# A change to a kernel

A Trainium2 kernel in raw Bass. Each change is traced through the code before it is run; then its result is given, and at the end why.

## The inputs

From the reference program:

~~~python
D_MODEL = 1024
BATCH = 1
SEQ = 1024
DEPTH = 2
DEC_BATCH = 8
DEC_SEQ = 4
PAST_LEN = 256
PAGE_SIZE = 128
N_A_LAYERS = DEPTH // 2
N_B_LAYERS = DEPTH - N_A_LAYERS
D_RNN = D_MODEL
N_LRU_BLOCKS = 8
LRU_BLOCK = D_RNN // N_LRU_BLOCKS
LRU_C = 8.0
CONV_A_WIDTH = 4
N_HEADS = 16
HEAD_DIM = D_MODEL // N_HEADS
D_FF = 3 * D_MODEL
CONV_F_WIDTH = 3
Q_BLOCK = 128
FORGET_BIAS_OFFSET = 3.0
RMS_EPS = 1e-6
kernel_name = "yoco_hawk_fox_convffn_step"
~~~

The reference program's inputs, by name, type and shape:

~~~text
x_prompt: float32 [1, 1024, 1024]
x_sample: float32 [8, 4, 1024]
cache_k: float32 [20, 128, 16, 64]
cache_v: float32 [20, 128, 16, 64]
cache_logf: float32 [20, 128, 16]
state_lru_h: float32 [1, 8, 1024]
state_lru_conv: float32 [1, 8, 3, 1024]
state_ffn_conv: float32 [2, 8, 2, 3072]
page_table: int32 [8, 2]
norm_a_g: float32 [1, 1024]
w_a_in: float32 [1, 1024, 2048]
conv_a_w: float32 [1, 4, 1024]
conv_a_b: float32 [1, 1024]
w_a_gate: float32 [1, 8, 128, 256]
b_a_gate: float32 [1, 8, 256]
lru_lambda: float32 [1, 1024]
w_a_out: float32 [1, 1024, 1024]
norm_f_g: float32 [2, 1024]
w_f_in: float32 [2, 1024, 6144]
conv_f_w: float32 [2, 3, 3072]
conv_f_b: float32 [2, 3072]
w_f_out: float32 [2, 3072, 1024]
norm_kv_g: float32 [1024]
w_kv: float32 [1024, 2064]
b_forget: float32 [16]
norm_b_g: float32 [1, 1024]
w_q: float32 [1, 1024, 1024]
w_o: float32 [1, 1024, 1024]
norm_out_g: float32 [1024]
~~~

## The kernel

This version passes the check below. Parts that the changes do not touch are left out, as marked.

~~~python
from contextlib import ExitStack
import numpy as np
import concourse.bass as bass
from concourse import mybir
F32 = mybir.dt.float32
F32R = mybir.dt.float32r
BF16 = mybir.dt.bfloat16
I32 = mybir.dt.int32
ALU = mybir.AluOpType
ACT = mybir.ActivationFunctionType
P = 128
D = 1024
KT = D // P
# ... lines 14 to 16 left out
T = SEQ + NS
# ... lines 18 to 20 left out
NHP = NH // 2
# ... lines 22 to 25 left out
FSTEPS = DF // P // FT
FJ = 2 * FT + KT
NQB = SEQ // P
# ... lines 29 to 35 left out
UNITS = 1 + 2 * NQB
# ... lines 37 to 41 left out
J_FG = J_F0 + FSTEPS * FJ
J_QKV = J_FG + 1
J_O = J_QKV + 3 * NHP
EARLY = 5
HK = KT // 2
J_LATE = J_O + EARLY
J_F1 = J_LATE + KT
J_END = J_F1 + FSTEPS * FJ
BLOCKS = [7, 6, 1, 0, 5, 4, 3, 2]
UNIT_OF = [None] + [(h, i) for h in range(2) for i in BLOCKS]
HI_SLOTS = [1, 6, 13]
LO_SLOTS = [2, 7, 14]
# ... lines 54 to 62 stand in the diff
def hybrid_step_kernel(nc, ins, outs):
    ctx = ExitStack()
    with ctx:
        base = (nc.sbuf_base + 31) // 32 * 32
        end = [base]
        def at(name, shape, dt, offset):
            return nc.alloc_sbuf_tensor_at(name, shape, dt, offset=offset)
        def region(floats):
            o = end[0]
# ... lines 72 to 74 left out
        def sem(name):
            return ctx.enter_context(nc.semaphore(name))
        o_x7 = end[0] + 4 * (KT - 1) * T
        X = at("X", [P, KT, T], F32, region(KT * T))
        o_x = region(2 * KT * T)
        end_x = o_x + 8 * KT * T
        XH = at("XH", [P, KT, T], F32R, o_x)
        XL = at("XL", [P, KT, T], F32R, o_x + 4 * KT * T)
# ... lines 83 to 150 left out
        YO = at("YO", [P, HK, 2, T], F32R, o_y)
        VV = at("VV", [P, NQB, 4, HD], F32R, o); o += 8 * SEQ
        SB = at("SB", [P, 2, SEQ], F32, o); o += 8 * SEQ
        o_p = o
        PTH = [at("PTH", [P, NQB, 2, P], F32R, o_p), at("PTH_odd", [P, NQB // 2, 2, P], F32R, o_u)]
        PTL = [at("PTL", [P, NQB, 2, P], F32R, o_p + 8 * SEQ),
               at("PTL_odd", [P, NQB // 2, 2, P], F32R, o_u + 4 * SEQ)]
# ... lines 158 to 181 left out
        nmax = at("nmax", [P, UNITS], F32, o_t)
        lsum = at("lsum", [P, UNITS], F32, o_t + 4 * 32)
        linv = at("linv", [P, UNITS], F32, o_t + 4 * 64)
# ... lines 185 to 196 left out
        def yo(k, part):
            return XL[:, 2 * k + part, :] if k < HK else YO[:, YO_HOME[k], part, :]
        def residual(d):
            return RES[:, d, :]
        def o_weights(J):
            if J < J_LATE:
                return ins["wo"][KT - EARLY + J - J_O][:, 0:HK * P]
            if J < J_LATE + KT - EARLY:
                return ins["wo"][J - J_LATE]
            return ins["wo"][J - J_LATE][:, HK * P:KT * P]
# ... lines 207 to 217 left out
        def bias_of(c, v):
            if v == 0:
                return DM
            if v <= NQB:
                return NF
            return NF_last if c == NHP - 1 else WR[:, (J_QKV + 3 * c + 5) % 2, :]
        def dec_home(c):
            return X[0:2 * NS, c if c > NHP - 4 else KT - 2, 0:P]
        def out_double(d, hp):
            h, i = UNIT_OF[2 * d + 2]
            return X[HALF[h], hp, P * i:P * (i + 2)]
        gain_ld, ones_ld, const_ld, gw_ld = sem("gain_ld"), sem("ones_ld"), sem("const_ld"), sem("gw_ld")
        x_ld = [sem(f"x_ld{n}") for n in range(KT)]
        raw_ld = [sem("raw_ld0"), sem("raw_ld1")]
        w_gained, w_hi, w_ready = sem("w_gained"), sem("w_hi"), sem("w_ready")
        job_done, acc_read = sem("job_done"), sem("acc_read")
# ... lines 234 to 253 left out
        nf_ld, nf_odd, sel_ld, mask_ready = sem("nf_ld"), sem("nf_odd"), sem("sel_ld"), sem("mask_ready")
        logits_seen, probs_seen = sem("logits_seen"), sem("probs_seen")
        cc_ld = [sem(f"cc_ld{b}") for b in range(DB)]
        q_hi, q_lo, k_hi, k_lo, qd_done = sem("q_hi"), sem("q_lo"), sem("k_hi"), sem("k_lo"), sem("qd_done")
        v_t, v_hi, v_lo, vn_rd = sem("v_t"), sem("v_hi"), sem("v_lo"), sem("vn_rd")
        qk_done, s_read, e_done, rl_done = sem("qk_done"), sem("s_read"), sem("e_done"), sem("rl_done")
        p_norm, t_done, pt_hi, pt_lo = sem("p_norm"), sem("t_done"), sem("pt_hi"), sem("pt_lo")
        ptx_zero, zero_seen, dec_out, dec_t = sem("ptx_zero"), sem("zero_seen"), sem("dec_out"), sem("dec_t")
# ... lines 262 to 268 stand in the diff
        def wait(eng, s, v):
            if not isinstance(v, int) or v > 0:
                eng.wait_ge(s, v)
        def wait_apart(eng, s, v, seen):
            eng.wait_ge(s, v)
            if not isinstance(v, int):
                eng.sem_inc(seen, 1)
        def fixed(first, per, step):
            return (first + per * step, 0, 0) if isinstance(step, int) else (first, per, step)
        def shape_of(J):
            for f in (J_F0, J_F1):
                if f <= J < f + FSTEPS * FJ:
                    return (KT * P if (J - f) % FJ < 2 * FT else FT * P), False
            if J == J_FG:
                return KT * NH, True
            if J_O <= J < J_F1 and not J_LATE <= J < J_LATE + KT - EARLY:
                return HK * P, False
            return KT * P, J_QKV <= J < J_O
        def load_weights(sp, src, first, per=0, step=0):
            first, per, step = fixed(first, per, step)
            J, par, (n, _) = first + per * step, first % 2, shape_of(first)
            wait(sp, w_ready, J - 1)
            sp.dma_start(WR[:, par, 0:n], src).then_inc(raw_ld[par], 16)
        def gate_raw():
            return WR[:, J_FG % 2, 0:KT * NH].rearrange("p (k m) -> p k m", m=NH)
        def gate_rows(lo):
            w = WH[:, J_FG % 2, 0:KT * (GLO + NH)].rearrange("p (k m) -> p k m", m=GLO + NH)
            return w[:, :, lo:lo + NH]
        def hi_weights(act, first, per=0, step=0):
            first, per, step = fixed(first, per, step)
            if first >= J_END:
                return
            J, par, (n, gained) = first + per * step, first % 2, shape_of(first)
            if gained:
                act.wait_ge(w_gained, J - J_FG + 1)
            else:
                act.wait_ge(raw_ld[par], 16 * (first // 2 + 1 + per // 2 * step))
            wait(act, job_done, J - 1)
            if first == J_FG:
                nc.scalar.activation(gate_rows(0), gate_raw(), ACT.Copy).then_inc(w_hi, 1)
                return
            nc.scalar.activation(WH[:, par, 0:n], WR[:, par, 0:n], ACT.Copy).then_inc(w_hi, 1)
        def lo_weights(dve, first, per=0, step=0):
            first, per, step = fixed(first, per, step)
            if first >= J_END:
                return
            J, par, (n, _) = first + per * step, first % 2, shape_of(first)
            dve.wait_ge(w_hi, J + 1)
            if first == J_FG:
                nc.vector.tensor_tensor(gate_rows(GLO), gate_raw(), gate_rows(0).bitcast(F32),
                                        ALU.subtract).then_inc(w_ready, 1)
                return
            nc.vector.tensor_tensor(WL[:, par, 0:n], WR[:, par, 0:n], WH[:, par, 0:n].bitcast(F32),
                                    ALU.subtract).then_inc(w_ready, 1)
# ... lines 323 to 331 left out
        def job(pe, first, per, step, xh, xl, nk=KT, before_k=None, after_k=None, m=P, freed=None):
            J, par = first + per * step, first % 2
            pe.wait_ge(w_ready, J + 1)
            wait(pe, acc_read, J - 1)
            for k in range(nk):
# ... lines 337 to 339 left out
                if k == nk - 1:
                    mm.then_inc(job_done, 1)
# ... lines 342 to 347 left out
        def split_hi(act, p, d, ready, value, gain=None, split=True):
            act.wait_ge(ready, value)
            if split and gain is None:
                nc.scalar.activation(XH[:, d, :], X[:, d, :], ACT.Copy).then_inc(x_hi, 1)
            elif split:
                nc.scalar.activation(XH[:, d, :], X[:, d, :], ACT.Identity,
# ... lines 354 to 356 left out
            nc.scalar.activation(square_to(d), X[:, d, :], ACT.Square).then_inc(sq_done, 1)
        def split_lo(dve, p, d, gain=None):
            dve.wait_ge(x_hi, KT * p + d + 1)
            if gain is None:
                ins_ = nc.vector.tensor_tensor(XL[:, d, :], X[:, d, :], XH[:, d, :].bitcast(F32), ALU.subtract)
            else:
                ins_ = nc.vector.scalar_tensor_tensor(XL[:, d, :], X[:, d, :], gains[:, gain, d:d + 1],
                                                      XH[:, d, :].bitcast(F32), ALU.mult, ALU.subtract)
            ins_.then_inc(x_lo, 1)
        def add_square(pool, p, d):
# ... lines 367 to 369 left out
            nc.gpsimd.tensor_tensor(RS[:, :], RS[:, :], square_to(d), ALU.add).then_inc(sq_sum, 1)
# ... lines 371 to 409 left out
        def _(sp):
            for n in range(KT):
                sp.dma_start(X[:, n, :], ins["xT"][n]).then_inc(x_ld[n], 16)
                if n == 0:
                    sp.dma_start(gains[:, :, :], ins["gains"]).then_inc(gain_ld, 16)
                if n < 2:
                    load_weights(sp, ins["wa"][n], n)
# ... lines 417 to 424 left out
            for J in range(2, J_AOUT + 3):
                load_weights(sp, ins["wa"][J], J)
            for n in range(KT):
                sp.wait_ge(y_lo, n + 1)
                sp.dma_start(X[:, n, :], ins["xT"][n]).then_inc(x_ld[n], 16)
                if n >= 3:
                    load_weights(sp, ins["wa"][J_AOUT + n], J_AOUT + n)
# ... lines 432 to 437 left out
            def ffn(L, step):
                first, fs = (J_F0, J_F1)[L], L * FSTEPS + step
# ... lines 440 to 442 left out
                for j in range(2 * FT):
                    load_weights(sp, ins["wfi"][L, step, j], first + j, FJ, step)
                for d in range(KT):
                    load_weights(sp, ins["wfo"][L, step, d], first + 2 * FT + d, FJ, step)
                    if d == 1:
                        sp.wait_ge(f_rows, 2 * FT * (fs + 1))
                        sp.dma_start(outs["ffn_p"][L, step], fop[:, :, :]).then_inc(f_out, 16)
                        sp.dma_start(outs["ffn_s"][L, step], fos[:, :, :, :]).then_inc(f_out, 16)
            ffn(0, 0)
            for step in range(1, FSTEPS - 1):
                ffn(0, step)
# ... lines 454 to 460 stand in the diff
                              (maskF, "mask")):
                sp.dma_start(dst[:, :], ins[name]).then_inc(b_const, 16)
            load_weights(sp, ins["wqkv"][0, 2], J_QKV + 2)
            sp.wait_ge(const_ld, 64)
            page = [sp.value_load(ptab[0:1, j:j + 1], min_val=0, max_val=ins["clf"].shape[0] - 1)
                    for j in range(DB * NPG)]
            for b in range(DB):
                for g in range(NPG):
# ... lines 469 to 482 left out
            load_weights(sp, ins["wqkv"][1, 0], J_QKV + 3)
            sp.wait_ge(acc_read, J_QKV + 2)
# ... lines 485 to 493 left out
            def pair(c, t):
                hp, u0, last = c + 2 * t, UNITS * c + 2 * UNITS * t, c == NHP - 1
                if c == 0:
                    keys_twice(0, 0, 0)
                sp.wait_ge(acc_read, J_QKV + 3 * c + 3 + 6 * t)
                sp.dma_start(outs["v"][hp], VS[:, :]).then_inc(v_out, 16)
                wait(sp, s_read, u0)
                if c == 0:
                    sp.dma_start(NF[:, :], ins["nf"][0, :].partition_broadcast(P)).then_inc(nf_ld, 16)
                if not last:
                    load_weights(sp, ins["wqkv"][hp + 1, 1], J_QKV + 3 * c + 4, 6, t)
                else:
# ... lines 506 to 511 stand in the diff
                    sp.wait_ge(pv_done, PVS * c + 1 + 2 * PVS * t)
                    load_cache("ck", hp + 1)
                keys_twice(c, t, 1)
                if last:
                    sp.wait_ge(k_out, 16 * NHP)
                else:
                    sp.wait_ge(w_ready, J_QKV + 3 * c + 6 + 6 * t)
                sp.dma_start(bias_of(c, 1 + NQB)[:, 0:SEQ],
                             ins["nf"][2 * hp + 1, :].partition_broadcast(P)).then_inc(nf_odd, 16)
                if not last:
                    sp.wait_ge(s_read, u0 + 1 + NQB)
                    sp.dma_start(NF[:, :], ins["nf"][2 * hp + 2, :].partition_broadcast(P)).then_inc(nf_ld, 16)
                if c == NHP - 2:
                    load_weights(sp, o_weights(J_O), J_O)
                elif not last:
                    load_weights(sp, ins["wqkv"][hp + 2, 0], J_QKV + 3 * c + 6, 6, t)
                if not last:
                    sp.wait_ge(acc_read, J_QKV + 3 * c + 5 + 6 * t)
# ... lines 530 to 536 stand in the diff
            for step in range(1, FSTEPS - 1):
                ffn(1, step)
            ffn(1, FSTEPS - 1)
            for c, (a, b) in enumerate(YCHUNKS):
                for d in range(0, KT, 2):
                    sp.wait_ge(yo_done, KT * c + d + 2)
                    sp.dma_start(outs["y"][d:d + 2, :, a:b].rearrange("d p t -> p d t"),
                                 X[:, d:d + 2, a:b]).then_inc(y_out, 16)
            sp.wait_ge(y_out, 16 * len(YCHUNKS) * KT // 2)
# ... lines 546 to 550 left out
        def _(pool):
# ... lines 552 to 561 left out
            for n in range(KT):
                pool.wait_ge(acc_read, rec_job(n) + 1)
# ... lines 564 to 570 left out
            pool.wait_ge(job_done, J_F0)
# ... lines 572 to 579 left out
            for d in range(1, KT):
                if d >= KT - 2:
                    gain(J_FG + d - (KT - 2))
# ... lines 583 to 590 left out
            gain(J_QKV + 3)
            def pair(c, t):
                if c == 0:
                    pool.wait_ge(df_mm, 1)
                else:
                    wait_apart(pool, pv_done, PVS * c - 1 + 2 * PVS * t, zero_seen)
                for g in range(NPG):
                    nc.gpsimd.memset(PTX[g], 0.0).then_inc(ptx_zero, 1)
                for r in (4, 5, 6):
# ... lines 600 to 609 stand in the diff
        @block.scalar
        def _(act):
            act.wait_ge(a_pad, 1)
            nc.scalar.activation(rcol[:, 9:10], rcol[:, 10:11], ACT.Sqrt).then_inc(root_ready, 1)
            act.wait_ge(gain_ld, 16)
            for d in range(KT):
                act.wait_ge(x_ld[d], 16)
                nc.scalar.activation(YH[:, d, :], X[:, d, :], ACT.Identity,
                                     scale=gains[:, 0, d:d + 1]).then_inc(x_hi, 1)
                nc.scalar.activation(SQ[d], X[:, d, :], ACT.Square).then_inc(sq_done, 1)
                if d < 2:
                    hi_weights(act, d)
# ... lines 622 to 655 left out
            def coefficients(n, weights=None):
# ... lines 657 to 659 left out
                if weights is not None:
                    hi_weights(act, weights)
# ... lines 662 to 665 left out
            def branch(n):
                act.wait_ge(acc_read, branch_job(n) + 1)
# ... lines 668 to 670 left out
            def y_split_hi(n):
                if n < KT - 1:
                    act.wait_ge(x_free, n + 1)
                else:
                    act.wait_ge(job_done, J_AOUT)
                act.wait_ge(y_done, 2 * (n + 1))
                nc.scalar.activation(YH[:, n, :], X[:, n, :], ACT.Copy).then_inc(y_hi, 1)
            hi_weights(act, 2)
            hi_weights(act, 3)
# ... lines 680 to 684 left out
            hi_weights(act, branch_job(0) + 2)
            gate_sigmoids(1)
            hi_weights(act, rec_job(2) + 2)
            coefficients(0)
            branch(0)
            for n in range(1, KT - 1):
# ... lines 691 to 693 left out
                if n > 1:
                    hi_weights(act, rec_job(n + 1) + 2)
# ... lines 696 to 708 left out
            hi_weights(act, J_AOUT + 1)
# ... lines 710 to 712 left out
            for d in range(KT):
                hi_weights(act, J_AOUT + d + 2)
                split_hi(act, 1, d, acc_read, J_AOUT + d + 1, gain=1)
# ... lines 716 to 719 left out
            def ffn(L, step, last):
                first = (J_F0, J_F1)[L]
                act.wait_ge(f_par, 32 * (L * FSTEPS + step + 1))
                conv_rows(0)
                for j in range(FJ):
                    f = j // 2
                    F = L * FSTEPS * FT + f + FT * step
                    hi_weights(act, first + j + 2, FJ, step)
# ... lines 728 to 742 left out
                    elif last and j < FJ - 1 + (L == 0):
# ... lines 744 to 746 left out
                        split_hi(act, 2 + 2 * L, d, acc_read, first + j + 1 + FJ * step, split=(L == 0))
            def ffn_layer(L):
                act.wait_ge(job_done, (J_F0, J_F1)[L])
# ... lines 750 to 755 left out
            hi_weights(act, J_FG + 2)
# ... lines 757 to 760 left out
            hi_weights(act, J_FG + 3)
            hi_weights(act, J_FG + 4)
            def queries_hi(c, t, h):
                act.wait_ge(acc_read, J_QKV + 3 * c + 1 + 6 * t)
                if c > 0:
                    act.wait_ge(qk_done, UNITS * (c - 1) + 1 + (h + 1) * NQB + 2 * UNITS * t)
                nc.scalar.activation(QHL[h][HALF[h], :], QS[HALF[h], 0:SEQ], ACT.Copy).then_inc(q_hi, 1)
            def keys_hi(c, t, h):
                act.wait_ge(acc_read, J_QKV + 3 * c + 2 + 6 * t)
                if c > 0:
                    act.wait_ge(qk_done, UNITS * (c - 1) + 1 + (h + 1) * NQB + 2 * UNITS * t)
# ... lines 772 to 781 left out
            def pair(c, t):
                hp, u0 = c + 2 * t, UNITS * c + 2 * UNITS * t
                def jq(r):
                    return J_QKV + 3 * c + r, 6, t
                if c == 0:
                    queries_hi(0, 0, 0)
                    keys_hi(0, 0, 0)
                for v in range(UNITS + 3):
                    if v == 1:
# ... lines 791 to 798 stand in the diff
                        act.wait_ge(s_read, UNITS * NHP)
                        act.wait_ge(k_out, 16 * NHP)
                        o_split_hi(6)
                        hi_weights(act, J_LATE + 1)
                    if v == Q_SLOT and c < NHP - 1:
                        queries_hi(c + 1, t, 0)
                    if v == K_SLOT and c < NHP - 1:
                        keys_hi(c + 1, t, 0)
                    if v < UNITS:
# ... lines 808 to 830 left out
                    elif 2 <= v <= UNITS:
# ... lines 832 to 836 left out
                        act.wait_ge(pv_done, PVS * c + 1 + 2 * PVS * t)
                        nc.scalar.activation(dec_home(c), O_ps[0:2 * NS, 0:P], ACT.Copy).then_inc(dec_out, 1)
                    if v == 3:
                        act.wait_ge(dec_t, c + 1 + 2 * t)
                        for h in range(2):
                            o_d = O_ps[HALF[h], P:P + 2 * NS].rearrange("p (b h j) -> p b h j", h=2, j=DS)
                            last_ = nc.scalar.activation(X[HALF[h], hp, SEQ:T].rearrange("p (b j) -> p b j", j=DS),
                                                         o_d[:, :, h, :], ACT.Copy)
# ... lines 845 to 865 stand in the diff
            act.wait_ge(o_half, PVS * NHP)
            act.wait_ge(o_read, NQB * NHP)
            o_split_hi(KT - 1)
            for d in range(KT):
                hi_weights(act, J_LATE + d + 2)
                split_hi(act, 3, d, acc_read, J_LATE + d + 1, gain=4)
            root(act, 3)
            ffn_layer(1)
# ... lines 874 to 883 left out
            for c, (a, b) in enumerate(YCHUNKS):
                act.wait_ge(y_evicted, c + 1)
                act.wait_ge(sq_sum, 7 * 3 + 5)
                nc.scalar.activation(U[:, 1, a:b], X[:, KT - 1, a:b], ACT.Square).then_inc(y_squared, 1)
# ... lines 888 to 892 left out
        def _(pe):
# ... lines 894 to 924 left out
            k_step(KT - 1, 0, 0, YH, YL, KT).then_inc(job_done, 1)
# ... lines 926 to 933 left out
            k_step(KT - 1, 1, 1, YH, YL, KT).then_inc(job_done, 1)
            for J in range(2, J_AOUT):
                n = J // 2 - 1 if J == 2 else (J - 1) // 2
                last = J == J_AOUT - 1
# ... lines 938 to 941 left out
                job(pe, J, 0, 0, YH, YL, after_k=between, freed=x_free if last else None)
            for J in (J_AOUT, J_AOUT + 1):
                pe.wait_ge(w_ready, J + 1)
                pe.wait_ge(acc_read, J - 1)
# ... lines 946 to 950 left out
            for J in (J_AOUT, J_AOUT + 1):
                k_step(KT - 1, J % 2, J % 2, YH, YL, KT).then_inc(job_done, 1)
            for J in range(J_AOUT + 2, J_F0):
                job(pe, J, 0, 0, YH, YL)
            def ffn(L, step, head=False, tail=False):
                first = (J_F0, J_F1)[L]
                for j in range(2 * FT):
                    job(pe, first + j, FJ, step, XH, XL,
# ... lines 959 to 970 left out
            pe.wait_ge(w_ready, J_FG + 1)
            pe.wait_ge(acc_read, J_FG - 1)
            for k in range(KT):
                stream_ready(2)(k)
                w = WH[:, J_FG % 2, k * (GLO + NH):(k + 1) * (GLO + NH)]
                for y, part in ((XH, 0), (XL, 1)):
                    for ch in range(3):
                        mm = nc.tensor.matmul(psum[0:GLO + NH, ch, 0:CH], w, y[:, k, ch * CH:(ch + 1) * CH],
                                              start=(k == 0 and part == 0), stop=(k == KT - 1 and part == 1),
                                              skip_group_check=True)
            mm.then_inc(job_done, 1)
            mean_square(pe, 2)
            job(pe, J_QKV, 0, 0, XH, XL)
            job(pe, J_QKV + 1, 0, 0, XH, XL)
# ... lines 985 to 987 left out
            def decay_rows(k):
                if k != KT - 2:
                    return
                pe.wait_ge(acc_read, J_QKV + 2)
# ... lines 992 to 999 left out
            job(pe, J_QKV + 2, 0, 0, XH, XL, before_k=decay_rows)
            def pair(c, t):
                u0, last = UNITS * c + 2 * UNITS * t, c == NHP - 1
                steps = [(n, k) for n in range(3 * EARLY if last else len(CHUNKS)) for k in range(HK if last else KT)]
                def bank_free(n):
                    if n < 2:
                        pe.wait_ge(acc_read, J_QKV + 3 * (c + 1) + 6 * t)
                    elif n % 3 == 1:
                        pe.wait_ge(acc_read, J_QKV + 3 * (c + 1) + n // 3 + 6 * t)
                    else:
                        pe.wait_ge(qkv_rd, 6 * c + 2 * ((n - 2) // 3) + (n - 2) % 3 + 1 + 12 * t)
                def project():
                    n, k = steps.pop(0)
                    r, ch = (n // 3, n % 3) if last else CHUNKS[n]
                    nk = HK if last else KT
# ... lines 1015 to 1021 left out
                    if last and n == 0:
                        pe.wait_ge(o_lo, k + 1)
                    yh, yl = (yo(k, 0), yo(k, 1)) if last else (XH[:, k, :], XL[:, k, :])
                    for w, y, part in ((wh, yh, 0), (wh, yl, 1), (wl, yh, 2)):
                        mm = nc.tensor.matmul(A_ps[(c + n) % 2], w, y[:, ch * CH:(ch + 1) * CH],
                                              start=(k == 0 and part == 0), stop=(k == nk - 1 and part == 2),
                                              skip_group_check=True)
                    if k == nk - 1:
                        mm.then_inc(job_done if n % 3 == 2 else qkv_mm, 1)
                def values():
                    pe.wait_ge(acc_read, J_QKV + 3 * c + 3 + 6 * t)
                    wait(pe, pt_lo, (UNITS - 1) * (c + 2 * t))
                    for kb in range(NQB):
# ... lines 1035 to 1038 left out
                    wait(pe, o_read, NQB * c + 2 * NQB * t)
                    nc.tensor.transpose(O_ps[0:NS, 0:P], VS[:, SEQ:T], ident[:, :]).then_inc(v_t, 1)
                def logits(v):
# ... lines 1042 to 1060 left out
                    if v in (1, 1 + NQB):
# ... lines 1062 to 1065 left out
                    kll = KLL1_last if last and h == 1 else KLL[h]
# ... lines 1067 to 1073 left out
                def turn(v):
# ... lines 1075 to 1089 left out
                    else:
                        pe.wait_ge(pt_lo, (UNITS - 1) * c + other + 2 * (UNITS - 1) * t)
# ... lines 1092 to 1113 left out
                def product(d):
# ... lines 1115 to 1119 left out
                    elif c or d:
                        pe.wait_ge(o_read, NQB * c + d - 1 + 2 * NQB * t)
                    for y, part in ((pt_buf(PTH, c, d), 0), (pt_buf(PTL, c, d), 1)):
                        if part == 1:
                            pe.wait_ge(pt_lo, (UNITS - 1) * c + v + 2 * (UNITS - 1) * t)
# ... lines 1125 to 1132 left out
                for v in range(UNITS + 2):
                    if v < UNITS:
# ... lines 1135 to 1137 left out
                    for _ in range((LAST_STEPS if last else STEPS)[v]):
# ... lines 1139 to 1143 left out
                    if 1 <= v <= UNITS:
# ... lines 1145 to 1147 left out
            def o_step(d, k, chunks):
                J, k0 = J_LATE + d, 0 if d < KT - EARLY else HK
                pe.wait_ge(o_lo, k + 1)
                wh = WH[:, J % 2, (k - k0) * P:(k - k0 + 1) * P]
                wl = WL[:, J % 2, (k - k0) * P:(k - k0 + 1) * P]
                for w, y, part in ((wh, yo(k, 0), 0), (wh, yo(k, 1), 1), (wl, yo(k, 0), 2)):
                    for ch in chunks:
                        mm = nc.tensor.matmul(psum[:, 3 * (J % 2) + ch, 0:CH], w, y[:, ch * CH:(ch + 1) * CH],
                                              start=(k == k0 and part == 0), stop=(k == KT - 1 and part == 2),
                                              skip_group_check=True)
                if k == KT - 1:
                    mm.then_inc(job_done, 1)
            over_pairs(pair)
            pe.wait_ge(w_ready, J_LATE + 1)
            pe.wait_ge(s_read, UNITS * NHP)
            for k in range(KT - 1):
                o_step(0, k, (0, 1))
            pe.wait_ge(o_read, NQB * NHP)
# ... lines 1166 to 1168 left out
            for d in range(1, KT):
                pe.wait_ge(w_ready, J_LATE + d + 1)
                pe.wait_ge(acc_read, J_LATE + d - 1)
                for k in range(0 if d < KT - EARLY else HK, KT):
# ... lines 1173 to 1193 left out
            pe.wait_ge(acc_read, J - 1)
# ... lines 1195 to 1211 left out
        def _(dve):
            for d in range(KT):
                dve.wait_ge(x_hi, d + 1)
                nc.vector.scalar_tensor_tensor(YL[:, d, :], X[:, d, :], gains[:, 0, d:d + 1],
                                               YH[:, d, :].bitcast(F32), ALU.mult, ALU.subtract).then_inc(x_lo, 1)
                if d < 2:
                    lo_weights(dve, d)
                if d > 0:
                    dve.wait_ge(sq_done, d + 1)
                    wait(dve, sq_acc, d - 1)
                    nc.vector.tensor_tensor(SQ[0], SQ[0], SQ[d], ALU.add).then_inc(sq_acc, 1)
# ... lines 1223 to 1243 left out
            def rec_in(n):
                J, b = rec_job(n), n % 2
                dve.wait_ge(job_done, J + 1)
                if n >= 2:
                    dve.wait_ge(a_rows, 2 * (n - 1))
                scaled_in(dve, J % 2, RB[:, b, :], WA - 1, DS + WA - 1).then_inc(acc_read, 1)
                lo_weights(dve, J + 2)
            def conv(n):
# ... lines 1252 to 1258 left out
                dve.wait_ge(acc_read, rec_job(n) + 1)
                nc.vector.tensor_scalar(XC[:, b, 0:CW], RB[:, b, 3:RW], apar[:, n, 3:4], apar[:, n, 4:5],
                                        ALU.mult, ALU.add).then_inc(a_conv, 1)
                for s in (2, 1):
                    dve.wait_ge(a_conv, 3 * n + 3 - s)
                    nc.vector.scalar_tensor_tensor(XC[:, b, 0:CW], RB[:, b, s:s + CW], apar[:, n, s:s + 1],
                                                   XC[:, b, 0:CW], ALU.mult, ALU.add).then_inc(a_conv, 1)
                dve.wait_ge(a_conv, 3 * n + 3)
                nc.vector.scalar_tensor_tensor(XC[:, b, 0:SEQ], RB[:, b, 0:SEQ], apar[:, n, 0:1],
                                               XC[:, b, 0:SEQ], ALU.mult, ALU.add).then_inc(xc_done, 1)
                nc.vector.scalar_tensor_tensor(
# ... lines 1270 to 1272 left out
                    ALU.mult, ALU.add).then_inc(xc_done, 1)
# ... lines 1274 to 1277 left out
            def complement(n):
                dve.wait_ge(tanh_done, n + 1)
                dve.wait_ge(a0_done, n + 1)
                nc.vector.scalar_tensor_tensor(TM[:, n % 2, :], GR[:, n % 2, :], 1.0, TM[:, n % 2, :],
                                               ALU.add, ALU.mult).then_inc(m_done, 1)
# ... lines 1283 to 1290 left out
            def branch_in(n):
                J = branch_job(n)
                dve.wait_ge(job_done, J + 1)
                scaled(dve, J % 2, U[:, n % 2, :]).then_inc(acc_read, 1)
                lo_weights(dve, J + 2)
            def state(n):
# ... lines 1297 to 1304 left out
                nc.vector.tensor_tensor_scan(X[:, n, 0:SEQ], TM[:, b, 0:SEQ], GI[:, b, 0:SEQ], 0.0,
                                             ALU.mult, ALU.add).then_inc(scan_done, 1)
                own = [t[:, n, :, :].rearrange("p b r -> p (b r)") for t in (bS, aS)]
                nc.vector.tensor_tensor_scan(own[0], own[1], own[0], 0.0, ALU.mult, ALU.add).then_inc(hs_done, 1)
                dve.wait_ge(scan_done, n + 1)
                nc.vector.tensor_copy(hl[:, n, 0:1], X[:, n, SEQ - 1:SEQ]).then_inc(h_dec, 1)
                dve.wait_ge(hs_done, n + 1)
                nc.vector.tensor_copy(hl[:, n, 1:], bS[:, n, :, DS]).then_inc(h_dec, 1)
            def branch_y(n):
# ... lines 1314 to 1316 left out
                nc.vector.tensor_tensor(X[:, n, 0:SEQ], U[:, b, 0:SEQ], X[:, n, 0:SEQ], ALU.mult).then_inc(y_done, 1)
                nc.vector.tensor_tensor(X[:, n, SEQ:T].rearrange("p (b r) -> p b r", r=DS),
                                        U[:, b, SEQ:T].rearrange("p (b r) -> p b r", r=DS),
                                        bS[:, n, :, 1:], ALU.mult).then_inc(y_done, 1)
            def y_split_lo(n):
                dve.wait_ge(y_hi, n + 1)
                nc.vector.tensor_tensor(YL[:, n, :], X[:, n, :], YH[:, n, :].bitcast(F32),
# ... lines 1324 to 1361 left out
            for d in range(KT):
                J = J_AOUT + d
                dve.wait_ge(job_done, J + 1)
                dve.wait_ge(x_ld[d], 32)
                nc.vector.tensor_tensor(thirds(X[:, d, :]), acc(J % 2), thirds(X[:, d, :]),
                                        ALU.add).then_inc(acc_read, 1)
                lo_weights(dve, J + 2)
                split_lo(dve, 1, d, gain=1)
            inverse(dve, 1)
            def ffn(L, step, last):
                first = (J_F0, J_F1)[L]
                def y_add(d):
# ... lines 1374 to 1376 left out
                    nc.vector.tensor_tensor(RS[:, :], RS[:, :], square_to(d), ALU.add).then_inc(sq_sum, 1)
# ... lines 1378 to 1381 left out
                for j in range(FJ - (last and L == 1)):
                    J, slot, f = first + j + FJ * step, (first + j) % 2, j // 2
                    F = L * FSTEPS * FT + f + FT * step
                    dve.wait_ge(job_done, J + 1)
                    if j < 2 * FT and j % 2 == 0:
                        wait(dve, f_rows, 2 * F)
                        scaled_in(dve, slot, GB, WF - 1, DS + WF - 1).then_inc(acc_read, 1)
                        if f > 0:
                            hidden_lo(f - 1)
                        lo_weights(dve, first + j + 2, FJ, step)
# ... lines 1392 to 1394 left out
                        dve.wait_ge(acc_read, J + 1)
                        nc.vector.tensor_scalar(CB[:, c, 0:FW], GB[:, 2:GW], fpar[:, f, 2:3], fpar[:, f, 3:4],
                                                ALU.mult, ALU.add).then_inc(f_c1, 1)
                        dve.wait_ge(f_c1, F + 1)
                        nc.vector.scalar_tensor_tensor(CB[:, c, 0:FW], GB[:, 1:1 + FW], fpar[:, f, 1:2],
                                                       CB[:, c, 0:FW], ALU.mult, ALU.add).then_inc(f_c2, 1)
                        dve.wait_ge(f_c2, F + 1)
                        nc.vector.scalar_tensor_tensor(CB[:, c, 0:SEQ], GB[:, 0:SEQ], fpar[:, f, 0:1],
                                                       CB[:, c, 0:SEQ], ALU.mult, ALU.add).then_inc(f_c3, 1)
                        nc.vector.scalar_tensor_tensor(
# ... lines 1405 to 1407 left out
                            ALU.mult, ALU.add).then_inc(f_c3, 1)
                    elif j < 2 * FT:
                        wait(dve, h_lo, F - 1)
                        scaled(dve, slot, U[:, f % 2, :]).then_inc(acc_read, 1)
                        lo_weights(dve, first + j + 2, FJ, step)
                        dve.wait_ge(f_gelu, F + 1)
                        dve.wait_ge(acc_read, J + 1)
# ... lines 1415 to 1418 left out
                    else:
                        d = j - 2 * FT
                        nc.vector.tensor_tensor(thirds(X[:, d, :]), acc(slot), thirds(X[:, d, :]),
                                                ALU.add).then_inc(acc_read, 1)
                        lo_weights(dve, first + j + 2, FJ, step)
                        if last and L == 0:
                            split_lo(dve, 2, d)
                        if last and L == 1 and d > 1:
                            y_add(d - 1)
                if last and L == 1:
# ... lines 1429 to 1436 left out
            lo_weights(dve, J_FG + 2)
            dve.wait_ge(job_done, J_FG + 1)
            zf, lf = KS[0:NH, :], VS[0:NH, :]
            nc.vector.tensor_tensor(thirds(zf), psum[0:NH, 0:3, 0:CH], thirds(RS[0:NH, :]), ALU.mult)
            nc.vector.tensor_tensor(thirds(lf), psum[GLO:GLO + NH, 0:3, 0:CH], thirds(RS[GLO:GLO + NH, :]),
                                    ALU.mult).then_inc(acc_read, 1)
            dve.wait_ge(acc_read, J_FG + 1)
            dve.wait_ge(b_const, 16 * B_CONSTS)
            nc.vector.scalar_tensor_tensor(zf, zf, bfg[:, 0:1], lf, ALU.add, ALU.add).then_inc(fg_step, 1)
# ... lines 1446 to 1451 left out
            nc.vector.tensor_tensor_scan(KS[0:NH, 0:SEQ], ON16[:, :], lf[:, 0:SEQ], 0.0,
                                         ALU.mult, ALU.add).then_inc(fg_step, 1)
# ... lines 1454 to 1456 left out
            dve.wait_ge(job_done, J_QKV + 1)
            scaled(dve, J_QKV % 2, QS[:, :]).then_inc(acc_read, 1)
            lo_weights(dve, J_FG + 3)
            nc.vector.memset(QXd[:, :, :], 0.0).then_inc(qx_zero, 1)
            nc.vector.memset(QD[:, :, :, :], 0.0).then_inc(qx_zero, 1)
            dve.wait_ge(job_done, J_QKV + 2)
            dve.wait_ge(nf_out, 16)
            scaled(dve, (J_QKV + 1) % 2, KS[:, :]).then_inc(acc_read, 1)
            lo_weights(dve, J_FG + 4)
# ... lines 1466 to 1468 left out
            def chunk_in(c, t, n, out):
                r, ch = CHUNKS[n]
                if n % 3 == 2:
                    dve.wait_ge(job_done, J_QKV + 3 * (c + 1) + r + 1 + 6 * t)
                else:
                    dve.wait_ge(qkv_mm, 6 * c + 2 * r + n % 3 + 1 + 12 * t)
                cols = slice(ch * CH, (ch + 1) * CH)
                nc.vector.tensor_tensor(out[:, cols], A_ps[(c + n) % 2], RS[:, cols], ALU.mult
                                        ).then_inc(acc_read if n % 3 == 2 else qkv_rd, 1)
            def v_in(c, t):
                if c == 0:
                    dve.wait_ge(job_done, J_QKV + 3)
                    scaled(dve, 1, VS[:, :]).then_inc(acc_read, 1)
# ... lines 1482 to 1484 left out
            def decode_queries(c, t):
                wait(dve, qk_done, UNITS * (c - 1) + 1 + 2 * UNITS * t if c else 0)
# ... lines 1487 to 1506 left out
                nc.vector.tensor_tensor(VV[:, :, 0:4:3, :],
                                        T_ps[:, 0:SEQ].rearrange("p (a h d) -> p a h d", h=2, d=HD),
                                        VV[:, :, 1:3, :].bitcast(F32), ALU.subtract).then_inc(v_lo, 1)
            def add_halves(c, t, d):
                h = UNIT_OF[2 * d + 2][0]
                x = out_double(d, c + 2 * t)
                dve.wait_ge(o_half, PVS * c + d + 2 + 2 * PVS * t)
                nc.vector.tensor_tensor(x, o_double(d)[HALF[h], :], x, ALU.add).then_inc(o_read, 1)
# ... lines 1515 to 1526 stand in the diff
                    if v == 1:
                        dve.wait_ge(nf_ld, 16 * (c + 1) + 32 * t)
                    if v == 1 + NQB:
                        dve.wait_ge(nf_odd, 16 * (c + 1) + 32 * t)
                    wait_apart(dve, qk_done, u0 + v + 1, logits_seen)
                    nc.vector.tensor_tensor_reduce(
                        sb(c, v)[0:rows, 0:n], S_ps[0:rows, 0:n], bias_of(c, v)[0:rows, 0:n],
                        -SCALE, 3.0e38, ALU.add, ALU.min, nmax[0:rows, v:v + 1]).then_inc(s_read, 1)
# ... lines 1535 to 1540 left out
                                            linv[0:rows, v:v + 1], None, ALU.mult).then_inc(p_norm, 1)
                def probs_lo(v):
                    if v == 1:
                        dve.wait_ge(v_out, 16 * (c + 1) + 32 * t)
                    dve.wait_ge(pt_hi, u0 + v + 1)
                    nc.vector.tensor_tensor(pt_unit(PTL, c, v), t_blocks(c, v), pt_unit(PTH, c, v).bitcast(F32),
                                            ALU.subtract).then_inc(pt_lo, 1)
                def inserted_last(v):
                    if v == 1:
# ... lines 1550 to 1565 stand in the diff
                    if c == NHP - 1:
                        return inserted_last(v)
                    if v == 1:
                        queries_lo(c, t, 1)
                    if v in LO_SLOTS:
                        lo_weights(dve, J_QKV + 3 * c + 4 + LO_SLOTS.index(v), 6, t)
                    if v in (3, 5, 8):
                        chunk_in(c, t, (3, 5, 8).index(v), QS)
                    if v == 6:
# ... lines 1575 to 1585 left out
                    if v == UNITS - 1:
                        dve.wait_ge(v_out, 16 * (c + 1) + 32 * t)
                        dve.wait_ge(pv_done, PVS * c + 6 + 2 * PVS * t)
                        chunk_in(c, t, 6, VS)
                    if v >= 6 and v % 2 == 0:
                        add_halves(c, t, (v - 6) // 2)
                for v in range(UNITS + 1):
                    if v < UNITS:
                        maximum(v)
                        inserted(v)
                        normalise(v)
# ... lines 1597 to 1603 stand in the diff
            def o_split_lo(d):
                dve.wait_ge(o_hi, d + 1)
# ... lines 1606 to 1613 stand in the diff
                    dve.wait_ge(qkv_mm, 6 * (NHP - 1) + 2 * e + ch + 1)
                r = residual(KT - EARLY + e)[:, ch * CH:(ch + 1) * CH]
                nc.vector.tensor_tensor(r, A_ps[(NHP - 1 + n) % 2], r, ALU.add
                                        ).then_inc(acc_read if ch == 2 else qkv_rd, 1)
            dve.wait_ge(qx_zero, 2)
            dve.wait_ge(f_out, 32 * FSTEPS)
            decode_queries(0, 0)
            queries_lo(0, 0, 0)
            keys_lo(0, 0, 0)
# ... lines 1623 to 1640 stand in the diff
                for e in ([2 * d - 6, 2 * d - 5] if d in (3, 4) else [d - 1] if d > 4 else []):
                    split_lo(dve, 3, e, gain=4)
            split_lo(dve, 3, KT - 1, gain=4)
            inverse(dve, 3)
            ffn_layer(1)
            par = (J_END - 1) % 2
            def y_evict(c):
                a, b = YCHUNKS[c]
                dve.wait_ge(y_mm, c + 1)
                nc.vector.tensor_tensor(X[:, KT - 1, a:b], psum[:, 3 * par + c, 0:b - a], X[:, KT - 1, a:b],
                                        ALU.add).then_inc(y_evicted, 1)
            def y_sum(c):
# ... lines 1653 to 1655 left out
                nc.vector.tensor_tensor(RS[:, a:b], RS[:, a:b], U[:, 1, a:b], ALU.add).then_inc(y_summed, 1)
# ... lines 1657 to 1659 left out
            def y_scale(c, tiles):
# ... lines 1661 to 1663 left out
                for d in tiles:
                    nc.vector.scalar_tensor_tensor(X[:, d, a:b], X[:, d, a:b], gains[:, 5, d:d + 1],
# ... lines 1666 to 1714 left out
def kernel(x_prompt, x_sample, cache_k, cache_v, cache_logf, state_lru_h, state_lru_conv, state_ffn_conv,
# ... lines 1716 to 1755 left out
        **_constants(),
    }
    out_shapes = {
        "y": (KT, P, T), "k": (NHP, P, T), "v": (NHP, P, T), "logf": (NH, T), "hlast": (P, KT, 1 + DB),
        "conv_p": (P, KT, WA - 1), "conv_s": (P, KT, DB, WA - 1),
        "ffn_p": (2, FSTEPS, P, FT, WF - 1), "ffn_s": (2, FSTEPS, P, FT, DB, WF - 1),
    }
    nc = _bacc.Bacc("TRN2", target_bir_lowering=False, num_devices=1)
# ... lines 1764 to 1769 stand in the diff
    o = {n: np.asarray(r[f"out_{n}"]) for n in out_shapes}
    def rows(y):
        y = y.reshape(D, T)
        return c(y[:, :SEQ].T), c(y[:, SEQ:].T)
    (yp, ys), (kp, ks), (vp, vs) = rows(o["y"]), rows(o["k"]), rows(o["v"])
    heads = (NH, HD)
    h = o["hlast"].transpose(2, 1, 0).reshape(1 + DB, D)
    return (
# ... lines 1778 to 1785 left out
~~~

## The check

Each version is built for the chip and then run in the instruction-level simulator with its race detector on. The run must end, and the outputs must be finite and agree with the reference within bounds. A version can fail by a data race, a semaphore race, a deadlock, NaN or inf, wrong values, a read of memory that it has not written, or a refusal by the build. The simulator fills memory that was never written with NaN and refuses most reads of bytes that still belong to an earlier tile.

## Change 1, to the kernel above

~~~diff
--- before.py
+++ after.py
@@ -54,9 +54,9 @@
 Q_SLOT, K_SLOT = 10, 15
 STEPS = [4, 3, 2, 4, 5, 4, 3, 4, 3, 4, 3, 5, 4, 4, 3, 4, 3, 5, 5]
 CHUNKS = [(r, ch) for r in range(3) for ch in ((2, 1, 0) if r == 2 else (0, 1, 2))]
-LAST_STEPS = [0, 0, 0, 0, 0, 4, 4, 4, 4, 4, 4, 4, 4, 4, 4, 4, 4, 6, 6]
-LAST_HI = [5, 8, 11, 14]
-LAST_LO = {7: 1, 9: 2, 12: 3, 15: 4}
+LAST_STEPS = [0, 0, 0] + 14 * [4] + [2, 2]
+LAST_HI = [3, 6, 9, 12, 15]
+LAST_LO = {4: 1, 7: 2, 10: 3, 13: 4, 16: 5}
 YO_HOME = {4: 1, 5: 2, 6: 0, 7: 3}
 PVS = 1 + NQB
 GLO = 32
@@ -262,7 +262,8 @@
         pv_done, o_half, o_read = sem("pv_done"), sem("o_half"), sem("o_read")
         qkv_mm, qkv_rd = sem("qkv_mm"), sem("qkv_rd")
         k_out, v_out, kh_dup, kl_dup = sem("k_out"), sem("v_out"), sem("kh_dup"), sem("kl_dup")
-        o_hi, o_lo, sum_pool, sum_dve = sem("o_hi"), sem("o_lo"), sem("sum_pool"), sem("sum_dve")
+        o_hi, o_lo, x_out = sem("o_hi"), sem("o_lo"), sem("x_out")
+        r_ld = [sem(f"r_ld{n}") for n in range(KT)]
         yo_done, y_out = sem("yo_done"), sem("y_out")
         y_mm, y_evicted, y_squared, y_summed = sem("y_mm"), sem("y_evicted"), sem("y_squared"), sem("y_summed")
         y_col, y_root, y_rcol, y_rs = sem("y_col"), sem("y_root"), sem("y_rcol"), sem("y_rs")
@@ -454,7 +455,14 @@
             ffn(0, FSTEPS - 1)
             load_weights(sp, ins["wfg"], J_FG)
             load_weights(sp, ins["wqkv"][0, 0], J_QKV)
+            def keep_row(d):
+                sp.wait_ge(acc_read, J_FG - KT + d + 1)
+                sp.dma_start(ins["xs"][d], X[:, d, :]).then_inc(x_out, 16)
+            for d in range(KT - 3):
+                keep_row(d)
             load_weights(sp, ins["wqkv"][0, 1], J_QKV + 1)
+            for d in range(KT - 3, KT):
+                keep_row(d)
             sp.wait_ge(job_done, J_FG)
             sp.wait_ge(f_out, 32 * FSTEPS)
             for dst, name in ((C0, "c0"), (C1, "c1"), (CN, "cn"), (DM, "dm"), (bfg, "bfg"),
@@ -506,6 +514,12 @@
                     load_weights(sp, o_weights(J_O + 1), J_O + 1)
                 sp.wait_ge(qk_done, u0 + 1)
                 load_cache("cv", hp)
+                if last:
+                    load_weights(sp, o_weights(J_O + 2), J_O + 2)
+                    sp.wait_ge(x_out, 16 * KT)
+                    sp.wait_ge(job_done, J_O)
+                    for d in list(range(KT - EARLY, KT)) + list(range(KT - EARLY)):
+                        sp.dma_start(residual(d), ins["xs"][d]).then_inc(r_ld[d], 16)
                 if not last:
                     sp.dma_start(SEL[:, :], ins["sel"][hp + 1]).then_inc(sel_ld, 16)
                     load_weights(sp, ins["wqkv"][hp + 1, 2], J_QKV + 3 * c + 5, 6, t)
@@ -530,7 +544,7 @@
                     sp.dma_start(outs["k"][hp + 1], KS[:, :]).then_inc(k_out, 16)
                     keys_twice(c + 1, t, 0)
             over_pairs(pair)
-            for J in range(J_O + 2, J_F1):
+            for J in range(J_O + 3, J_F1):
                 load_weights(sp, o_weights(J), J)
             sp.wait_ge(job_done, J_LATE + 1)
             ffn(1, 0)
@@ -600,10 +614,6 @@
                     if J_QKV + 3 * c + r < J_O:
                         gain(J_QKV + 3 * c + r, 6, t)
             over_pairs(pair)
-            pool.wait_ge(job_done, J_O)
-            for d in range(2, KT):
-                nc.gpsimd.tensor_tensor(residual(d), XH[:, d, :].bitcast(F32), XL[:, d, :].bitcast(F32),
-                                        ALU.add).then_inc(sum_pool, 1)
             sum_squares(pool, 3)
             pool.wait_ge(job_done, J_F1)
             nc.gpsimd.memset(GB[:, 0:WF - 1], 0.0).then_inc(f_pad, 1)
@@ -791,8 +801,12 @@
                         queries_hi(c, t, 1)
                     if v == 6:
                         keys_hi(c, t, 1)
+                    if c == NHP - 1 and v == 0:
+                        act.wait_ge(job_done, J_O)
+                        act.wait_ge(o_read, NQB * HK)
+                        for k in range(HK - 1):
+                            o_split_hi(k)
                     if c == NHP - 1 and v == UNITS:
-                        hi_weights(act, J_LATE)
                         act.wait_ge(qk_done, UNITS * NHP)
                         o_split_hi(5)
                     if c == NHP - 1 and v == UNITS + 1:
@@ -845,21 +859,17 @@
                         last_.then_inc(o_half, 1)
                     if v in HI_SLOTS and c < NHP - 1:
                         hi_weights(act, *jq(4 + HI_SLOTS.index(v)))
-                    if c == NHP - 1 and 1 <= v <= HK:
-                        if v == 1:
-                            act.wait_ge(sum_dve, 2)
-                        else:
-                            act.wait_ge(sum_pool, 2 * v - 2)
-                        act.wait_ge(o_read, NQB * v)
-                        o_split_hi(v - 1)
+                    if c == NHP - 1 and v == 1:
+                        o_split_hi(HK - 1)
                     if c == NHP - 1 and v in LAST_HI:
                         hi_weights(act, J_O + 1 + LAST_HI.index(v))
-                    if c == NHP - 1 and v == 12:
+                    if c == NHP - 1 and v == 13:
                         act.wait_ge(o_read, NQB * HK + NQB)
                         act.wait_ge(qk_done, UNITS * (NHP - 1) + 1 + NQB)
                         o_split_hi(HK)
             def o_split_hi(d):
                 nc.scalar.activation(yo(d, 0), X[:, d, :], ACT.Copy).then_inc(o_hi, 1)
+            act.wait_ge(x_out, 16 * KT)
             over_pairs(pair)
             act.wait_ge(pv_done, PVS * NHP)
             act.wait_ge(v_out, 16 * NHP)
@@ -1515,12 +1525,11 @@
             def pair(c, t):
                 hp, u0 = c + 2 * t, UNITS * c + 2 * UNITS * t
                 v_in(c, t)
-                if c == NHP - 1:
-                    for d in range(2):
-                        nc.vector.tensor_tensor(residual(d), XH[:, d, :].bitcast(F32), XL[:, d, :].bitcast(F32),
-                                                ALU.add).then_inc(sum_dve, 1)
                 if c > 0:
                     add_halves(c - 1, t, NQB - 1)
+                if c == NHP - 1:
+                    o_split_lo(0)
+                    o_split_lo(1)
                 def maximum(v):
                     rows, n = (2 * NS, DK) if v == 0 else (P, P * (UNIT_OF[v][1] + 1))
                     wait(dve, t_done, u0 + max(v - 1, 0))
@@ -1550,16 +1559,14 @@
                         queries_lo(c, t, 1)
                     if v == 6:
                         keys_lo(c, t, 1)
-                    if v in (2, 3, 4):
-                        o_split_lo(v - 2)
-                    if v == HK:
-                        o_split_lo(HK - 1)
+                    if v in (1, 2):
+                        o_split_lo(v + 1)
                     if v in LAST_LO:
                         lo_weights(dve, J_O + LAST_LO[v])
-                    if v == 13:
+                    if v == 14:
                         o_split_lo(HK)
-                    if v >= 6:
-                        o_chunk(v - 6)
+                    if v >= 4:
+                        o_chunk(v - 4)
                     if v >= 6 and v % 2 == 0:
                         add_halves(c, t, (v - 6) // 2)
                 def inserted(v):
@@ -1597,7 +1604,7 @@
                     if v == 0:
                         values_lo(c, t)
                     if c == NHP - 1 and v == UNITS:
-                        o_chunk(UNITS - 6)
+                        o_chunk(UNITS - 4)
                     if v >= 2:
                         probs_lo(v - 1)
                 add_halves(c, t, NQB - 2)
@@ -1606,8 +1613,8 @@
                 nc.vector.tensor_tensor(yo(d, 1), X[:, d, :], yo(d, 0).bitcast(F32), ALU.subtract).then_inc(o_lo, 1)
             def o_chunk(n):
                 e, ch = n // 3, n % 3
-                if n == 0:
-                    dve.wait_ge(sum_pool, KT - 2)
+                if ch == 0:
+                    dve.wait_ge(r_ld[KT - EARLY + e], 16)
                 if ch == 2:
                     dve.wait_ge(job_done, J_O + e + 1)
                 else:
@@ -1623,18 +1630,18 @@
             dve.wait_ge(df_mm, 1)
             nc.vector.tensor_copy(DFc[:, :], S_ps[:, 0:DK]).then_inc(df_rd, 1)
             dve.wait_ge(lf_out, 16)
+            dve.wait_ge(x_out, 16 * KT)
             over_pairs(pair)
-            o_chunk(12)
-            lo_weights(dve, J_LATE)
             o_split_lo(5)
-            o_chunk(13)
+            o_chunk(14)
             o_split_lo(6)
-            o_chunk(14)
             add_halves(NHP - 1, 0, NQB - 1)
             o_split_lo(KT - 1)
             lo_weights(dve, J_LATE + 1)
             for d in range(KT):
                 dve.wait_ge(job_done, J_LATE + d + 1)
+                if d < KT - EARLY:
+                    dve.wait_ge(r_ld[d], 16)
                 nc.vector.tensor_tensor(thirds(X[:, d, :]), acc((J_LATE + d) % 2), thirds(residual(d)),
                                         ALU.add).then_inc(acc_read, 1)
                 lo_weights(dve, J_LATE + d + 2)
@@ -1764,6 +1771,7 @@
     ins = {n: nc.dram_tensor(f"in_{n}", v.shape, mybir.dt.from_np(v.dtype), kind="ExternalInput").ap()
            for n, v in arrays.items()}
     ins["nf"] = nc.dram_tensor("nf_scratch", (NH, SEQ), F32).ap()
+    ins["xs"] = nc.dram_tensor("x_scratch", (KT, P, T), F32).ap()
     outs = {n: nc.dram_tensor(f"out_{n}", s, F32, kind="ExternalOutput").ap() for n, s in out_shapes.items()}
     hybrid_step_kernel(nc, ins, outs)
     r = _run(nc, [{f"in_{n}": v for n, v in arrays.items()}], core_ids=[0]).results[0]
~~~

### Trace

1. The hunks in order.
- Constants: LAST_STEPS becomes three 0, fourteen 4, then 2, 2. LAST_HI becomes [3,6,9,12,15]. LAST_LO becomes {4:1,7:2,10:3,13:4,16:5}.
- Semaphores: sum_pool and sum_dve go; x_out and r_ld[0..7] come.
- SP: keep_row(d) stores X[:, d, :] to DRAM xs. In the last pair, weights J_O+2 load, then xs loads into residual(d).
- SP: the later weight loop starts at J_O+3.
- Pool: the residual sums go.
- ACT: o_split_hi(0..2) move to v == 0, o_split_hi(3) to v == 1, HK to v == 13; a wait on x_out is added before over_pairs.
- DVE: o_split_lo and o_chunk move; r_ld waits are added.
- Host: DRAM tensor xs, shape (KT, P, T).

2. Job numbers. J_LATE = J_O + 5. LAST_HI has five entries and gives J_O+1 to J_O+5 = J_LATE. The removed hi_weights(act, J_LATE) at v == UNITS is replaced by index 4 at v = 15. LAST_LO 16:5 replaces the removed lo_weights(dve, J_LATE). The sequence of w_hi and w_ready increments stays J_O+1..J_LATE, then J_LATE+1. No weight half is lost.

3. Step count. The last pair has 3*EARLY = 15 chunks times HK = 4 k, so 60 steps. The new list sums to 14*4 + 4 = 60, over 3+14+2 = 19 entries, which is UNITS + 2 = 19 as range(UNITS+2) needs. The old list was 12*4 + 12 = 60. Chunk m is projected at v = 3+m for m = 0..13; chunk 14 takes v = 17, 18.

4. o_chunk calls. v >= 4 gives o_chunk(v-4) inside inserted_last for v = 4..16: 0..12. At v == UNITS = 17, o_chunk(13). After the pairs, o_chunk(14). All 15 are consumed once, in order.

5. A_ps alternates over two buffers, (c+n) % 2. Is chunk n freed before n+2? bank_free(n) for n = 2: qkv_rd >= 6c + 1, from chunk 0 read; n = 3: qkv_rd >= 6c+2 from chunk 1; n = 4: acc_read >= J_QKV+3(c+1)+1 from chunk 2. DVE at v reads chunk v-4, PE at v projects chunk v-3. Chunk n at PE turn n+3 needs chunk n-2 read, at DVE turn n+2. PE at turn v therefore needs DVE's inserted slot v-1. DVE's maximum(v-1) needs logits(v-1), which PE issues at the start of turn v-1, before. DVE's o_chunk(v-5) needs PE's turn v-2. That order is satisfiable.

6. Weights against projection. Job J_O+1 starts at chunk 3, PE v = 6; lo for it is DVE slot 4, hi at ACT v = 3. hi_weights(J) waits job_done >= J-1, so hi for J_O+1 needs job_done J_O, that is job J_O-1 done. hi for J_O+2 at v = 6 needs job_done J_O+1: job J_O, chunk 2, PE v = 5. hi J_O+3 at v = 9 needs chunk 5 at PE v = 8. J_O+4 at 12 needs chunk 8 at PE 11. J_LATE at 15 needs chunk 11 at PE 14. Each leads by one turn. PE v = 9 needs w_ready J_O+3, from DVE slot 7, after ACT v = 6; this holds. PE v = 15 (chunk 12, job J_O+4) needs DVE slot 13 and ACT 12. The cycle question is whether ACT's turn 6 end can wait on PE 5 while PE 5 needs ACT turn 6; PE's turn 5 needs earlier probabilities only, as PE's turns follow ACT's exponentials. Parts of turn(v) are unprinted.

7. Raw weight buffers on SP. load_weights(J) waits w_ready >= J-1. For J_O+2 this is w_ready >= J_O+1, which means weight job J_O is split by DVE. In pair c = NHP-1, SP order: v store, s_read u0, J_O+1 load, qk_done u0+1, cv, J_O+2 load. WR[:, J_O % 2] is reused once J_O was split. Is bias_of in conflict? bias_of(NHP-1, v) for v > NQB is NF_last, for v in 1..NQB NF; for other pairs WR[:, (J_QKV+3c+5)%2]. For c = NHP-2, that parity is J_QKV+3NHP-1 = J_O-1, not J_O+2's parity; J_O+2 shares parity with J_O, so the odd bias buffer WR[(J_O-1)%2] is also the home of J_O+1, whose load waits on s_read u0 for the previous pair in full. The J_O+2 home held only J_O weights. That closes.

8. SP blocking. After J_O+2 come x_out >= 128 and job_done >= J_O. x_out: eight keep_row stores of 16 each, 128 = 16*KT. job_done J_O is reached by job J_O-1, the last QKV job, projected in pair NHP-2. Then later SP duties of the last pair: keys_twice(c, t, 1), k_out, nf_odd. SP issues the eight xs loads without waiting for anything from turn v > 0, so no cycle appears there.

9. keep_row(d) waits acc_read >= J_FG-KT+d+1. The last FFN step of layer 0 ends with the KT jobs J_FG-KT+d, whose DVE add writes X[:, d, :] and raises acc_read to J_FG-KT+d+1. The store reads the final value. The middle wait: w_ready of J_QKV+1 needs w_ready >= J_QKV = J_FG+1, so gate weights split; its DVE lo call for first+j+2 at j = FJ-2, which is d = KT-2 = 6. keep_row 0..4 precede that; the loads keep their pace. DVE's add for d does not wait on the stores.

10. Is X overwritten before its store finishes? Pair writers that name X are dec_home, out_double, the sample copy; ACT and DVE now wait x_out >= 128 before over_pairs. Decode-phase writers earlier: decode_queries writes QXd and QD, queries_lo(0,0,0) writes QHL[0] and keys_lo(0,0,0) writes KLL[0], by their names. Does the old value in X equal XH+XL? split_lo(2) has no gain, and XL = X-XH exactly up to fp32r rounding, so the residual is X.

11. Residual storage. RES is allocated in left-out lines. Old writers were Pool after job_done J_O for d >= 2, and DVE for d = 0, 1 after v_in(NHP-1), both reading XH and XL at the same d. The old DVE ones had no separate job_done J_O wait, but v_in consumed the last jobs. The new loads wait job_done >= J_O. If RES aliases XH, whose readers are the projections, that wait covers it. yo(k) for k < HK writes XL[:, 2k..2k+1], and ACT waits job_done J_O at v = 0, so the removed sum waits, which guarded XL reads by the sums, have no remaining reader to guard.

12. Could RES alias something that Pool's late writes or SB use? The same bytes were written at the earliest by the DVE sums, before DVE's maximum(0), and Pool's after its own pair loop. DMA writes now come after qk_done u0+1 and job_done J_O. For d >= 2 the old Pool write came after all of Pool's last pair, so an alias with Pool's gain temporaries would matter; gain ends before J_O, and w_ready J_O orders it. The layout itself is left out.

13. o_split_hi at ACT v = 0: o_read >= NQB*HK = 32. X tiles 0..2 hold heads; pairs finish in order, NQB per pair, so 32 means four pairs in full. The fourth, tile 3, is included too. The sample columns SEQ:T are written by ACT itself at v == 3 of each pair, with an o_half increment that add_halves waits for before it raises o_read, so ACT's wait o_read >= 32 covers them for o_split_hi. Could DVE and ACT block each other at that point? DVE calls o_split_lo(0) and (1) before maximum(0), waiting o_hi >= 1 and 2. ACT at v = 0 waits only job_done J_O and o_read 32, both from pair NHP-2 or earlier, and ACT's leftover turns of pair NHP-2 need add_halves calls that DVE issues before this point. PE's first step waits o_lo >= 4 at v = 3; o_split_lo(2), (3) are DVE slots 1 and 2, and o_split_hi(3) is ACT turn 1. No cycle.

15. PE's late part begins after w_ready >= J_LATE+1 and s_read >= UNITS*NHP. That w_ready now comes at DVE slot 16, ahead of o_chunk(12) and probs_lo(15), (16). Do o_step(0, k, (0, 1)) banks hit A_ps or T_ps? Formerly chunks 13 and 14, in both A_ps buffers, were still unread when o_step began, so A_ps lies elsewhere. The s_read wait guards S_ps, whose 1024 columns are two fp32 banks, matching chunks 0 and 1; the o_read wait precedes the remaining chunk. T_ps is not guarded by w_ready any more, and its address is left out; no printed line puts it there.

16. Residual reads. o_chunk with ch == 0 waits r_ld[3+e] for e = 0..4, tiles 3..7; the final loop waits r_ld[d] for d < 3. All eight tiles are awaited, each semaphore has one DMA of 16. SP issues them well before DVE slot 4, and o_chunk(0) cannot hold back qk_done u0+1.

17. SP tail: J_O+3 waits w_ready J_O+2 (DVE slot 4) and is needed by ACT v = 9; the SP waits between them, k_out and keys_twice, rest on work around turn 6 at latest. J_LATE's load waits w_ready J_LATE-1 (slot 10), needed at ACT 15.

18. keep_row again: SP constant loads and Pool's PTX memsets follow without x_out. They matter only if a left-out name overlays X; o_x7 shows some overlay of tile 7 exists, at a time not printed.

19. Weighing: counts, weights and waits agree, and no printed line shows a fault. The riskiest new access is the xs store reading X while pairs later write X, closed by `act.wait_ge(x_out, 16 * KT)` and its DVE twin. An unseen overlay or T_ps bank would give a data race. The forecast is a pass.

Verdict before the run: it passes the check (chance of passing: 72 in 100).

### Result

The version passed the check. It also gave the right result on a Trainium2 chip.

## Why change 1 passed

A near version failed with a data race:

~~~text
RaceCondition: Single-core race (core 0)
READ(RES_52) without proper synchronization with prior op WRITE(RES_52) that updates x_ld3 to 48, but this READ only waited on x_ld3 >= 32. The prior op is SDMA packets on HWDGE queue of SP (qSPDynamicHW) engines 0,1,2,3,4,5,6,7,8,9,10,11,12,13,14,15 (#533 on engine 0).
Prior Instruction I-1637 :  SP DMACopy wait:S[job_done]>=129 out=[dt.float32@RES_52_set+3168:[[8448, 128], [1, 1056]]] in=[dt.float32@x_scratch_set+405504:[[1056, 128], [1, 1056]]] queue=qSPDynamicHW mode=Copy oob_is_err=True cce_op=AluOpType.bypass single_packet=False ant_dge_precooked=True  update:S[x_ld3]+=16
[cut]
~~~

From that version to this one:

~~~diff
--- before.py
+++ after.py
@@ -264,4 +264,5 @@
         k_out, v_out, kh_dup, kl_dup = sem("k_out"), sem("v_out"), sem("kh_dup"), sem("kl_dup")
         o_hi, o_lo, x_out = sem("o_hi"), sem("o_lo"), sem("x_out")
+        r_ld = [sem(f"r_ld{n}") for n in range(KT)]
         yo_done, y_out = sem("yo_done"), sem("y_out")
         y_mm, y_evicted, y_squared, y_summed = sem("y_mm"), sem("y_evicted"), sem("y_squared"), sem("y_summed")
@@ -519,5 +520,5 @@
                     sp.wait_ge(job_done, J_O)
                     for d in list(range(KT - EARLY, KT)) + list(range(KT - EARLY)):
-                        sp.dma_start(residual(d), ins["xs"][d]).then_inc(x_ld[d], 16)
+                        sp.dma_start(residual(d), ins["xs"][d]).then_inc(r_ld[d], 16)
                 if not last:
                     sp.dma_start(SEL[:, :], ins["sel"][hp + 1]).then_inc(sel_ld, 16)
@@ -1614,5 +1615,5 @@
                 e, ch = n // 3, n % 3
                 if ch == 0:
-                    dve.wait_ge(x_ld[KT - EARLY + e], 32)
+                    dve.wait_ge(r_ld[KT - EARLY + e], 16)
                 if ch == 2:
                     dve.wait_ge(job_done, J_O + e + 1)
@@ -1641,5 +1642,5 @@
                 dve.wait_ge(job_done, J_LATE + d + 1)
                 if d < KT - EARLY:
-                    dve.wait_ge(x_ld[d], 32)
+                    dve.wait_ge(r_ld[d], 16)
                 nc.vector.tensor_tensor(thirds(X[:, d, :]), acc((J_LATE + d) % 2), thirds(residual(d)),
                                         ALU.add).then_inc(acc_read, 1)
~~~

The easiest place to break is the return of the residual. SP loads each row with `sp.dma_start(residual(d), ins["xs"][d]).then_inc(r_ld[d], 16)`. DVE reads rows 3 to 7 in `o_chunk` after `dve.wait_ge(r_ld[KT - EARLY + e], 16)`, and rows 0 to 2 in the final loop after `dve.wait_ge(r_ld[d], 16)`. Each `r_ld` semaphore starts unused and counts one DMA, so 16 means that this row has landed.

The near version reused `x_ld[d]`. The two earlier `ins["xT"]` loads had already raised it to 16 and then 32, so the reload moves it to 48. Its `wait_ge(x_ld[...], 32)` was therefore met before the reload. The message says this: the WRITE "updates x_ld3 to 48", the READ "only waited on x_ld3 >= 32". The offset 3168 = 3 × 1056 is row 3, which the first `o_chunk` reads; that this chunk holds the flagged READ is likely, since the read's instruction is cut.

The deciding rule is in the message and the code's counts. The Trainium skill's DMA page adds that only the full increment shows that all data landed.

The stores are guarded separately: `x_out` must reach 128 before ACT and DVE enter the pairs. A run without that wait was not run.

The trace in hindsight. The forecast was right. Step 16 decided it: rows 3..7 and 0..2 are all awaited, and each `r_ld` has one DMA of 16. The trace did not compare this with the used-up `x_ld`, and step 19 ranked `x_out` higher.

Step 14 is false in "PE's first step waits o_lo >= 4 at v=3": `pe.wait_ge(o_lo, k + 1)` makes the first step wait for 1, and the fourth (k = 3) for 4. Step 7's conclusion stands: pair NHP-3's odd bias used index J_O-4, the same parity, but the load of J_O-2 had replaced it before J_O was loaded.

Steps 10, 11, 12, 15 and 18 rest partly on left-out lines (layout, `decode_queries`, `v_in`, the `T_ps` bank). The pass settles those overlay doubts for this version.

To carry over. When a spilled buffer is reloaded by DMA, count every earlier increment of the completion semaphore the reader waits on: a reused one needs the new total (48 here), a fresh one needs 16.
